# A change to a kernel

A Trainium2 kernel in raw Bass. Each change is traced through the code before it is run; then its result is given, and at the end why.

## The inputs

From the reference program:

~~~python
D_MODEL = 1024
BATCH = 1
SEQ = 256
DEPTH = 2
ATTN_HEADS = 8
ATTN_HEAD_DIM = 64
ATTN_WIDTH = ATTN_HEADS * ATTN_HEAD_DIM
IDX_HEADS = 4
IDX_HEAD_DIM = 64
MAX_TOPK = 256
Q_BLOCK = 128
HGRN_HEADS = 4
HGRN_KEY_DIM = 128
HGRN_VAL_DIM = 128
HGRN_F_WIDTH = HGRN_HEADS * HGRN_KEY_DIM
HGRN_WIDTH = HGRN_HEADS * HGRN_VAL_DIM
HGRN_CHUNK = 64
D_FF = -(-8 * D_MODEL // (3 * 256)) * 256
ROPE_THETA = 10000.0
EPS = 1e-6
IN_WIDTHS = (ATTN_WIDTH, ATTN_WIDTH, ATTN_WIDTH,
             IDX_HEADS * IDX_HEAD_DIM, IDX_HEAD_DIM, IDX_HEADS,
             HGRN_F_WIDTH, HGRN_F_WIDTH, HGRN_WIDTH, HGRN_WIDTH,
             D_MODEL, D_MODEL)
D_IN = sum(IN_WIDTHS)
DEPTH_2 = 1
D_MIX = D_MODEL
ATTN_WIDTH_2 = D_MIX // 2
HEAD_DIM = 64
N_HEADS = ATTN_WIDTH_2 // HEAD_DIM
CONV_WIDTH = D_MIX - ATTN_WIDTH_2
CONV_GROUPS = CONV_WIDTH // HEAD_DIM
CONV_K = 31
D_IN_2 = 3 * ATTN_WIDTH_2 + N_HEADS + 2 * CONV_WIDTH
D_FF_2 = int(math.ceil((8 * D_MODEL / 3) / 256) * 256)
def setup_inputs(seed=0):
    out = dict(first_inputs(seed))
    for name, value in second_inputs(seed + 1).items():
        if name != "x":
            out[name + "_2"] = value
    return out
def setup_inputs(seed=0):
    import zlib
    import numpy as np
    out = dict(_drawn_inputs(seed))
    spreads = {}
    factors = {'norm_mix': 4.07,
     'norm_ffn': 4.4,
     'q_norm': 8.0,
     'k_norm': 8.0,
     'hgrn_norm': 8.0,
     'hgrn_lower_bound': 6.234,
     'conv_b_2': 64.0,
     'conv_ln_g_2': 37.312,
     'conv_ln_b_2': 200.0,
     'mix_pre_g_2': 13.019,
     'mix_post_g_2': 34.224,
     'ffn_pre_g_2': 27.312,
     'ffn_post_g_2': 36.6,
     'ada_b_2': 4.0}
    for name, (base, spread) in spreads.items():
        noise = np.random.default_rng([zlib.crc32(name.encode()), seed]).standard_normal(out[name].shape)
        drawn = base * np.exp(spread * noise) if base else spread * noise
        out[name] = __import__('jax').numpy.asarray(drawn.astype(out[name].dtype))
    for name, factor in factors.items():
        out[name] = (out[name] * factor).astype(out[name].dtype)
    return out
~~~

## The kernel

This version passes the check below. Parts that the changes do not touch are left out, as marked.

~~~python
import math
from contextlib import ExitStack
import numpy as np
import concourse.bass as bass
from concourse import mybir
F32 = mybir.dt.float32
F32R = mybir.dt.float32r
I32 = mybir.dt.int32
U8 = mybir.dt.uint8
ALU = mybir.AluOpType
ACT = mybir.ActivationFunctionType
AX = mybir.AxisListType.X
P = 128
D = 1024
T = 256
NT = T // P
KC = D // P
DH = 64
H = 8
# ... lines 20 to 23 left out
FF = 2816
FS = FF // 256
CONV_K = 31
SCALE = DH ** -0.5
# ... lines 28 to 33 left out
SPL = 3
UC = 256
# ... lines 36 to 41 left out
CCOLS = {"ident": (0, 128), "vis": (128, 256), "inv": (384, 32), "eps": (416, 1)}
# ... lines 43 to 56 left out
def plan_units():
    units = []
    for b in range(2):
        units += [("tw", b, "ix" + str(j), W_IQ, UC + IKW) for j in range(2)]
        for name, w, kind, n in (("aq", W_AQ, "tw", 2), ("ak", W_AK, "tw", 2), ("av", W_AV, "tw", 2),
                                 ("hf", W_HF, "fm", 2), ("hq", W_HQ, "fm", 2), ("hg", W_HG, "fm", 2),
                                 ("ga", W_GA, "fm", 2), ("hi", W_HI, "tw", 2)):
# ... lines 64 to 68 left out
        units += ffn_units(b)
    for name, w, kind in (("gate0", V_GATE, "fm"), ("val0", V_VAL, "fm"), ("f", V_F, "fm"),
                          ("gate1", V_GATE + UC, "fm"), ("val1", V_VAL + UC, "fm"),
# ... lines 72 to 83 stand in the diff
ADA_STEPS = sorted(set(ADA_STEP))
ADA_GROUPS = [[j for j in range(ADA_LAYER) if ADA_STEP[j] == i] for i in ADA_STEPS]
# ... lines 86 to 90 left out
for _m in range(len(UNITS)):
    LANDED.append((LANDED[_m - RAW] if _m >= RAW else 0) + 16 * dmas_of(_m))
# ... lines 93 to 99 stand in the diff
    kind, b, name = u[:3]
    if kind == "up":
# ... lines 102 to 109 stand in the diff
        if u[0] == "gate" and u[1] < 2 and u[2] == 0:
# ... lines 111 to 118 stand in the diff
        if u[0] == "tw" and e:
# ... lines 120 to 129 stand in the diff
                if bank in last:
                    free.append(last[bank])
                bank = (bank + 1) % 4
# ... lines 133 to 136 left out
BANKS, MOD_FREE = plan_banks()
def build(nc, a, out):
    base = (nc.sbuf_base + 31) // 32 * 32
    def at(name, shape, dt, off_kb):
        return nc.alloc_sbuf_tensor_at(name, shape, dt, offset=base + int(off_kb * 1024))[:]
    raw = [at(f"raw{i}", [P, 2048], F32, 8 * i) for i in range(RAW)]
    wh = [at(f"w_hi{i}", [P, 2048], F32R, 48 + 8 * i) for i in range(SPL)]
    wl = [at(f"w_lo{i}", [P, 2048], F32R, 72 + 8 * i) for i in range(SPL)]
    xT = at("xT", [P, KC, T], F32, 96)
    hh = at("h_hi", [P, KC, T], F32R, 104)
    hl = at("h_lo", [P, KC, T], F32R, 112)
    hn = at("h_norm", [P, KC, T], F32, 120)
# ... lines 149 to 151 left out
    rs = at("rstd", [P, T], F32, 198)
# ... lines 153 to 188 left out
    ya_h = at("ya_hi", [P, 4, T], F32R, 175)
    ya_l = at("ya_lo", [P, 4, T], F32R, 179)
# ... lines 191 to 204 left out
    sg = [at(f"silu_g{i}", [P, 512], F32, 183 + 2 * i) for i in range(2)]
    gu = at("gu", [P, 512], F32, 187)
    gu_h = [at(f"gu_hi{i}", [P, 2, T], F32R, 189 + 2 * i) for i in range(2)]
    gu_l = [at(f"gu_lo{i}", [P, 2, T], F32R, 193 + 2 * i) for i in range(2)]
# ... lines 209 to 211 left out
    yc_h = at("conv_out_hi", [P, 4, T], F32R, 148)
    yc_l = at("conv_out_lo", [P, 4, T], F32R, 155)
    sgate = at("conv_gate", [P, 2, T], F32, 192)
    lfa = at("f_abs", [8, T], F32, 152)
# ... lines 216 to 224 stand in the diff
        t = nc.alloc_sbuf_tensor_at(name, shape, dt, offset=top[0])[:]
# ... lines 226 to 231 left out
    ones = small("ones", [P, P])
# ... lines 233 to 242 left out
    mx = small("row_max", [P, NT, H])
    den = small("row_sum", [P, NT, H])
    cact = small("c_act", [P, KC])
    mod = small("mod", [P, 6, KC])
    gain = small("gain2", [P, 4, KC])
    flat_mod = mod.rearrange("p j c -> p (j c)")
    ones_r = at("ones_r", [P, P], F32R, 142)
    rs_t = small("rstd_of_token", [P, NT])
    sbias = at("shift_product", [P, 2, 2], F32, 146)
    assert top[0] <= nc.sbuf_usable_end, top[0] - nc.sbuf_usable_end
    ident = con[:, 0:P]
    vis = con[:, CCOLS["vis"][0]:CCOLS["vis"][0] + 256]
    inv = con[:, CCOLS["inv"][0]:CCOLS["inv"][0] + 32]
    eps = con[:, CCOLS["eps"][0]:CCOLS["eps"][0] + 1]
# ... lines 257 to 259 left out
    S = [nc.alloc_psum_tensor(f"stream{i}", [P, 512], F32)[:] for i in range(4)]
    A = [nc.alloc_psum_tensor(f"steps{i}", [P, 512], F32)[:] for i in range(4)]
    sem = nc.alloc_semaphore
    class Event:
        def __init__(self, name, n=1):
            self.sem, self.n, self.seen = sem(name), n, 0
        def at(self, b, i=0):
            return self.sem, b * self.n + i + 1
        def upto(self, b):
            return self.sem, (b + 1) * self.n
# ... lines 270 to 272 left out
        def step(self):
            self.count += 1
            self.last = (self.sem, self.count)
            return self.sem, 1
        def mark(self, event):
            event.seen += 1
            self.last = (event.sem, event.seen)
            return event.sem, 1
    landed = [sem(f"raw_landed{i}") for i in range(RAW)]
    ada_landed = [sem(f"ada_landed{i}") for i in range(2)]
    split_hi, split_lo, unit_done = sem("split_hi"), sem("split_lo"), sem("unit_done")
    def lo_at(m):
        return split_lo, m + 1
    ada_summed, ada_done = sem("ada_summed"), sem("ada_done")
    evac = {"act": sem("evac_by_act"), "dve": sem("evac_by_dve")}
# ... lines 288 to 291 left out
    n_sq, n_ms, n_rs, n_hn, n_hi, n_lo = (Event(n, k) for n, k in (
        ("norm_squares", 4), ("norm_sum", 1), ("norm_rstd", 1), ("norm_out", 4), ("norm_hi", 4), ("norm_lo", 4)))
    n_fold, p_fold = Event("norm_squares_folded", 4), Event("post_squares_folded", 4)
    p_sq, p_ms, p_rs = Event("post_squares", 4), Event("post_sum"), Event("post_rstd")
    x_hi, x_lo, n_rt, rt_set = Event("x_gained_hi", 4), Event("x_gained_lo", 4), Event("rstd_turned"), Event("rstd_of_token_set")
    sg_silu, d_part = Event("gate_silu_set", 2), Event("down_part", 3)
    x_new = Event("x_updated", 4)
    y_copied = Event("y2_copied", 4)
# ... lines 300 to 305 stand in the diff
    gains_set, ones_rounded = Event("gains_set"), Event("ones_rounded")
    sh_hi, sh_lo, v_sig, g_silu = (Event(n) for n in ("shift_hi", "shift_lo", "value_gate_set", "shifted_silu_set"))
    i_rot, i_t, iT_set = Event("index_rotated", 2), Event("index_transposed", 2), Event("index_T_set", 2)
# ... lines 309 to 312 left out
    a_lg, a_mx, a_ex, a_pt, a_pte, a_pv, a_y, a_yt, a_hi, a_lo = (Event(n, k) for n, k in (
        ("logits", 8), ("row_max_set", 2), ("probs_set", 2), ("probs_transposed", 6), ("probsT_set", 6),
        ("attended", 2), ("y_scaled", 2), ("y_transposed", 2), ("ya_hi_set", 2), ("ya_lo_set", 2)))
    r_k, r_m, r_lv, r_o, r_sq, r_var, r_rs, r_y, r_hi, r_lo, r_free, r_copy = (
        Event(n, k) for n, k in (
            ("keys_set", 1), ("decayed", 8),
            ("pair_products", 10), ("recurrence_out", 2), ("o_squares", 2), ("o_sum", 2), ("o_rstd", 2),
            ("yh_set", 1), ("yh_hi_set", 1), ("yh_lo_set", 1), ("pairs_taken", 5), ("blocks_copied", 3)))
# ... lines 321 to 326 left out
    f_gu, f_hi, f_lo = Event("gu_set", FS), Event("gu_hi_set", FS), Event("gu_lo_set", FS)
    evac["gu"] = f_gu.sem
    c_diag, c_tap, c_pe = Event("diagonals_set", 4), Event("last_chunk_summed"), Event("last_chunk_set")
    c_rows, v_set = Event("cum_rows_set"), Event("values_set")
    c_f, c_cum, c_conv, c_ms, c_mu, c_cen, c_sq, c_var, c_rs, c_aff, c_act, c_hi, c_lo = (
        Event(n, k) for n, k in (
            ("f_parts", 1), ("cum_set", 1), ("conv_set", 1), ("conv_sum", 1), ("conv_mean", 1),
            ("conv_centred", 1), ("conv_squares", 1), ("conv_var", 1), ("conv_rstd", 1), ("conv_affine", 4),
            ("conv_silu", 4), ("conv_hi_set", 4), ("conv_lo_set", 4)))
    def name_of(m):
        return UNITS[m][2]
# ... lines 338 to 352 stand in the diff
    def level_bank(i):
        return A[LEVEL_BANK[i]].rearrange("p (c q) -> p c q", c=RH)
# ... lines 355 to 370 left out
    def load(sp, m):
        slot, done = raw[m % RAW], landed[m % RAW]
        if m >= RAW:
            sp.wait_ge(*lo_at(m - RAW))
        kind, b, name, c, w = UNITS[m]
        if kind == "merge":
# ... lines 377 to 384 stand in the diff
            src = {"tm": "w_in", "tw": "w_in", "fm": "w_in", "out": "w_out", "gate": "w_ffn_in", "up": "w_ffn_in"}[kind]
            if b == 2:
                src = {"w_in": "w_in_2", "w_out": "w_o_2", "w_ffn_in": "w_ffn_in_2"}[src]
            ks = slice(0, KC) if kind != "tw" else slice(0, 4) if first_half(UNITS[m]) else slice(4, 8)
            sp.dma_start(slot[:, 0:held(m)].rearrange("p (k n) -> p k n", n=w),
                         block_cols(a[src], 0 if b == 2 else b, c, w)[:, ks, :]).then_inc(done, 16)
# ... lines 391 to 413 left out
    def _(pe):
        cur = [0]
        def three(dst, w_h, w_l, x_h, x_l, start, stop):
            pe.matmul(dst, w_h, x_h, start=start, stop=False, skip_group_check=True)
            pe.matmul(dst, w_h, x_l, start=False, stop=False, skip_group_check=True)
            return pe.matmul(dst, w_l, x_h, start=False, stop=stop, skip_group_check=True)
# ... lines 420 to 428 left out
        def first_merges(b):
# ... lines 430 to 432 left out
            for i in range(2):
                pe.wait_ge(*lo_at(m + i))
                for e, c in BANKS[m + i][1]:
                    pe.wait_ge(evac[e], c)
                merge_half(m + i, 0).then_inc(m_half.sem, 1)
# ... lines 438 to 450 stand in the diff
                lo = lo.rearrange("p (k n) -> p k n", k=n_k)
                pe.wait_ge(*lo_at(m))
                for e, c in BANKS[m][1]:
                    pe.wait_ge(evac[e], c)
# ... lines 455 to 473 left out
                elif kind == "tw":
                    k0 = 0 if first_half(UNITS[m]) else 4
                    for t, k in in_order(NT, 4):
# ... lines 477 to 480 left out
                        pe.matmul(dst, h_l[:, k0 + k, ts], hi[:, k, :], start=False, stop=False)
                        mm = pe.matmul(dst, h_h[:, k0 + k, ts], lo[:, k, :], start=False, stop=k0 + k == KC - 1)
                elif kind == "merge":
# ... lines 484 to 498 stand in the diff
                    pe.wait_ge(*f_lo.at(b, name))
                    for n in range(KC):
                        for k in range(2):
                            ws = (slice(None), k, slice(P * n, P * n + P))
# ... lines 503 to 505 left out
                        if name == FS - 1 and n in (1, 3, 5):
                            mm.then_inc(d_part.sem, 1)
                else:
                    for n, k in in_order(w // P, KC):
# ... lines 510 to 517 stand in the diff
                                   k == 0 and (n == 0 or own or not by_pair), k == KC - 1)
                        if between and n and k % 2:
                            between(k // 2)
                mm.then_inc(unit_done, 1)
# ... lines 522 to 546 left out
        def norm_sum(ni):
# ... lines 548 to 550 left out
            mm.then_inc(n_ms.sem, 1)
        def square_sum(ni, j):
            pe.wait_ge(*n_sq.at(ni, j))
            for k in (2 * j, 2 * j + 1):
# ... lines 555 to 565 stand in the diff
            return {2 * j: [x_lo.at(ni, j)] for j in pairs}
        def transposes(dst_banks, src, ev, chunks):
# ... lines 568 to 573 left out
        def attend(b, qt, free):
            n_s = P * (qt + 1)
            qs = slice(P * qt, P * qt + P)
            B = A
# ... lines 578 to 616 left out
        def last_chunk():
# ... lines 618 to 620 left out
            for j in range(CONV_K):
# ... lines 622 to 624 left out
                    pe.wait_ge(*c_diag.at(0, j // 8))
# ... lines 626 to 682 stand in the diff
            stream(1)
            pe.wait_ge(*n_rs.at(2 * b + 1))
            stream(3)
            stream(2, normed(2 * b + 1))
            for i in range(2, FS):
                if i - 2 in ADA_STEPS:
                    modulation(b, ADA_STEPS.index(i - 2))
                stream(3 if i < FS - 1 else 2)
# ... lines 691 to 830 left out
        first = attend(2, 0, [evacuated(unit(2, "k1"))])
# ... lines 832 to 843 left out
        next(second)
# ... lines 845 to 866 stand in the diff
        lane = Lane("act_lane")
        cur = [0]
# ... lines 869 to 872 left out
        def f(out_, in_, func, **kw):
            return act.activation(out_, in_, func, **kw)
# ... lines 875 to 882 left out
        def step():
            cur[0] += 1
        def split_ahead():
            split(cur[0] - 1 + SPL)
        def tick(n=1):
            for _ in range(n):
                step()
                split_ahead()
        def here():
            return cur[0] - 1
# ... lines 893 to 897 left out
        def b2(m):
            return bank(m).rearrange("p (c t) -> p c t", c=2)
        def rstd(dst, src, n, ev_in, ev_out, load=True):
            if load:
                act.preload_act_table_set("natural_log_exp_and_others")
            act.wait_ge(*ev_in)
            f(dst, src, ACT.Ln, scale=1.0 / n, bias=eps[0:dst.shape[0], :]).then_inc(*lane.step())
            act.wait_ge(*lane.last)
            f(dst, dst, ACT.Exp, scale=-0.5).then_inc(*lane.mark(ev_out))
        def shift_hi(i):
            f(xs_h[:, :, T:T + 2], mod[:, 3 * i, :].unsqueeze(2).broadcast_to([P, KC, 2]), ACT.Copy).then_inc(*lane.mark(sh_hi))
        def shifted_in(dst, m, func, event):
            act.wait_ge(*evacuated(m))
            for c in range(2):
                ins = f(dst[:, c, :], dst[:, c, :], func, bias=sbias[:, 0, c:c + 1])
                ins.then_inc(*(lane.mark(event) if c else lane.step()))
        def gained_hi(ni, g, j):
            dst = xg_h if ni < 4 else xs_h[:, :, 0:T]
            for k in (2 * j, 2 * j + 1):
                ins = f(dst[:, k, :], xT[:, k, :], ACT.Copy, scale=g(k))
                ins.then_inc(*(lane.mark(x_hi) if k % 2 else lane.step()))
        def square(ni, j):
            f(hn[:, 2 * j:2 * j + 2, :], xT[:, 2 * j:2 * j + 2, :], ACT.Square).then_inc(*lane.mark(n_sq))
        def normed_hi(ni):
            for j in range(4):
                act.wait_ge(*n_hn.at(ni, j))
                if ni < 4:
                    f(hh[:, 2 * j:2 * j + 2, :], hn[:, 2 * j:2 * j + 2, :], ACT.Copy).then_inc(*lane.mark(n_hi))
                else:
# ... lines 927 to 963 stand in the diff
            act.wait_ge(*a_mx.at(b, qt))
            for h in range(H):
                scale = qsc[:, H * qt + h:H * qt + h + 1] if b < 2 else SCALE
                ins = f(pr[:, h, 0:n_s], pr[:, h, 0:n_s], ACT.Exp, scale=scale, bias=mx[:, qt, h:h + 1],
                        accum_out=den[:, qt, h:h + 1])
# ... lines 969 to 983 left out
            src = (B[3] if qt == 0 else B[1]).rearrange("p (c q) -> p c q", c=4)
            f(ya_h[:, :, P * qt:P * qt + P], src, ACT.Copy).then_inc(*lane.mark(a_hi))
            yield
# ... lines 987 to 1000 stand in the diff
                    f(sg[i % 2], sg[i % 2], ACT.Silu).then_inc(*lane.mark(sg_silu))
                    if i == 0:
                        normed_hi(2 * b + 1)
                else:
                    unit_in()
                    if i >= 2:
                        act.wait_ge(*f_gu.at(b, i - 2))
                    f(sg[i % 2], bank(here()), ACT.Silu).then_inc(*emptied())
                tick()
                act.wait_ge(*f_gu.at(b, i))
                if i >= 2:
# ... lines 1012 to 1020 stand in the diff
# ... lines 1021 to 1023 left out
                        f(ada_h[:, j % 4, :], ada_sum[:, j % 4, :], ACT.Copy).then_inc(ada_hi, 1)
# ... lines 1025 to 1027 left out
        def wide_evac(dst, c=0):
# ... lines 1029 to 1252 left out
        f(lfa, z, ACT.Abs, bias=bf).then_inc(*lane.step())
        act.wait_ge(*lane.last)
        f(lfa, lfa, ACT.Exp, scale=-1.0).then_inc(*lane.step())
        act.wait_ge(*lane.last)
        f(lfa, lfa, ACT.Ln, bias=1.0).then_inc(*lane.mark(c_f))
# ... lines 1258 to 1267 left out
        for i, dst in enumerate((qa, ka)):
# ... lines 1269 to 1277 left out
        first, second = attend(2, 0), attend(2, 1)
# ... lines 1279 to 1287 left out
        next(first)
        next(second)
# ... lines 1290 to 1321 stand in the diff
        cur = [0]
        tt, ts_, stt = dve.tensor_tensor, dve.tensor_scalar, dve.scalar_tensor_tensor
# ... lines 1324 to 1333 left out
        def step():
            cur[0] += 1
        def split_ahead(behind=(0,)):
            for n in behind:
                split(cur[0] - 1 + SPL - n)
        def tick(n=1):
            for _ in range(n):
                step()
                split_ahead()
        def here():
            return cur[0] - 1
# ... lines 1345 to 1349 left out
        def fold(j, squares, done):
            dve.wait_ge(*squares)
            tt(hn[:, 2 * j, :], hn[:, 2 * j, :], hn[:, 2 * j + 1, :], ALU.add).then_inc(*lane.mark(done))
        def shift_lo(i):
            dve.wait_ge(*sh_hi.at(i))
            tt(xs_l[:, :, T:T + 2], mod[:, 3 * i, :].unsqueeze(2).broadcast_to([P, KC, 2]),
               xs_h[:, :, T:T + 2].bitcast(F32), ALU.subtract).then_inc(*lane.mark(sh_lo))
        def shifted_evac(dst, i, done):
            unit_in()
            for c in range(2):
                tt(dst[:, c, :], bank(here(), c)[:, 0:T], rs, ALU.mult).then_inc(*lane.step())
            for c in range(2):
                ins = dve.tensor_copy(sbias[:, i, c:c + 1], bank(here(), c)[:, T:T + 1])
                ins.then_inc(*(emptied() if c and done else lane.step()))
        def gained_lo(ni, g, j):
            hi, lo = (xg_h, xg_l) if ni < 4 else (xs_h[:, :, 0:T], xs_l[:, :, 0:T])
            dve.wait_ge(*x_hi.at(ni, j))
            for k in (2 * j, 2 * j + 1):
                ins = stt(lo[:, k, :], xT[:, k, :], g(k), hi[:, k, :].bitcast(F32), ALU.mult, ALU.subtract)
                ins.then_inc(*(lane.mark(x_lo) if k % 2 else lane.step()))
# ... lines 1370 to 1376 left out
        def normalise(ni, g, shift=None):
            def low(j):
                dve.wait_ge(*n_hi.at(ni, j))
                if shift:
                    for k in (2 * j, 2 * j + 1):
                        ins = stt(hl[:, k, :], hn[:, k, :], shift(k), hh[:, k, :].bitcast(F32), ALU.add, ALU.subtract)
                        ins.then_inc(*(lane.mark(n_lo) if k % 2 else lane.step()))
                    return
                tt(hl[:, 2 * j:2 * j + 2, :], hn[:, 2 * j:2 * j + 2, :], hh[:, 2 * j:2 * j + 2, :].bitcast(F32),
                   ALU.subtract).then_inc(*lane.mark(n_lo))
            dve.wait_ge(*n_rs.at(ni))
            for k in range(KC):
                ins = stt(hn[:, k, :], xT[:, k, :], g(k), rs, ALU.mult, ALU.mult)
                ins.then_inc(*(lane.mark(n_hn) if k % 2 else lane.step()))
                if k % 2 and k > 1:
                    low(k // 2 - 1)
            low(3)
# ... lines 1394 to 1476 left out
        def attend(b, qt, bias):
            n_s = P * (qt + 1)
            B = A
# ... lines 1480 to 1543 left out
        def feed_forward(b):
            if b < 2:
                dve.wait_ge(*cact_set.at(0))
# ... lines 1547 to 1557 stand in the diff
                        dve.wait_ge(*n_rs.at(2 * b + 1))
                    scaled_evac(sg[i % 2].rearrange("p (c t) -> p c t", c=2))
# ... lines 1560 to 1562 left out
                if late:
                    dve.wait_ge(*sg_silu.at(b, i))
# ... lines 1565 to 1586 stand in the diff
                tt(gu_l[i % 2].rearrange("p c t -> p (c t)"), gu,
                          gu_h[i % 2].rearrange("p c t -> p (c t)").bitcast(F32), ALU.subtract).then_inc(*lane.mark(f_lo))
# ... lines 1589 to 1600 left out
        def mixer(b):
# ... lines 1602 to 1737 left out
            for j in range(4):
# ... lines 1739 to 1743 left out
                tt(x, A[j], x, ALU.add).then_inc(*lane.mark(x_new))
                if j:
                    gained_lo(2 * b + 2, next_gain, j - 1)
# ... lines 1747 to 1764 stand in the diff
            tt(m, b0, b1, ALU.max).then_inc(*lane.step())
            dve.wait_ge(*lane.last)
            tt(lbt[:, 0, :], b0, m, ALU.subtract).then_inc(*lane.step())
            tt(lbt[:, 1, :], b1, m, ALU.subtract).then_inc(*lane.mark(lb_max))
# ... lines 1769 to 1878 left out
        first, second = (attend(2, qt, vis[:, T - P * (qt + 1):T]) for qt in range(NT))
# ... lines 1880 to 1900 left out
        dve.wait_ge(*c_rs.at(0))
        for c in range(4):
            stt(cv[:, c, :], cv[:, c, :], pc("ln_g", c), rs, ALU.mult, ALU.mult).then_inc(*lane.mark(c_aff))
# ... lines 1904 to 1933 stand in the diff
        return np.ascontiguousarray(x).reshape(-1, P).T
# ... lines 1935 to 1937 left out
    parts = [cols(i[n]) for n in ("norm_mix", "norm_ffn", "hgrn_norm", "hgrn_lower_bound", "mix_pre_g_2",
# ... lines 1939 to 1980 left out
~~~

## The check

Each version is built for the chip and then run in the instruction-level simulator with its race detector on. The run must end, and the outputs must be finite and agree with the reference within bounds. A version can fail by a data race, a semaphore race, a deadlock, NaN or inf, wrong values, a read of memory that it has not written, or a refusal by the build. The simulator fills memory that was never written with NaN and refuses most reads of bytes that still belong to an earlier tile.

## Change 1, to the kernel above

~~~diff
--- before.py
+++ after.py
@@ -72,12 +72,12 @@
                           ("q0", V_Q, "fm"), ("q1", V_Q + UC, "fm"), ("k0", V_K, "fm"), ("k1", V_K + UC, "fm"),
                           ("v0", V_V, "tm"), ("v1", V_V + UC, "tm")):
         units.append((kind, 2, name, w, UC if name != "f" else P))
-    units += [("out", 2, j, UC * j, UC) for j in range(4)]
+    units += [("tout", 2, j, 0, 0) for j in range(4)]
     units += ffn_units(2)
     return units
 UNITS = plan_units()
 U0 = {b: min(n for n, u in enumerate(UNITS) if u[1] == b) for b in range(3)}
-UOUT = {b: min(n for n, u in enumerate(UNITS) if u[:2] == ("out", b)) for b in range(3)}
+UOUT = {b: min(n for n, u in enumerate(UNITS) if u[0] in ("out", "tout") and u[1] == b) for b in range(3)}
 UFF = {b: min(n for n, u in enumerate(UNITS) if u[:2] == ("gate", b)) for b in range(3)}
 ADA_LAYER = 12
 ADA_STEP = (1, 2, 3, 3, 4, 5, 5, 6, 6, 7, 8, 8)
@@ -93,7 +93,7 @@
 def scaled_after(u):
     return u[1] < 2 and (u[2] in ("ix0", "ix1", "aq0", "aq1", "ak0", "ak1") or u[0] in ("gate", "up") and u[2] < 2)
 def shifted(u):
-    return u[1] == 2 and (u[2] in ("gate0", "val0") or u[0] in ("gate", "up") and u[2] == 0)
+    return u[1] == 2 and u[2] in ("gate0", "val0")
 def first_half(u):
     return u[0] == "tw" and u[2][-1] == "0"
 def evac_engine(u):
@@ -102,8 +102,7 @@
         return "gu"
     if kind == "merge" or (kind == "out" and b < 2) or (kind == "gate" and scaled_after(u)) or name in ("val0", "val1", "f") or shifted(u):
         return "dve"
-    return None if kind == "down" or first_half(u) else "act"
-TURN_FREE = []
+    return None if kind in ("down", "tout") or first_half(u) else "act"
 def plan_banks():
     count, bank, last, out, free_at = {"act": 0, "dve": 0, "gu": 0}, 0, {}, [], []
     for u in UNITS:
@@ -111,8 +110,6 @@
             free_at.append(last[3])
             last[3] = ("mod", len(ADA_GROUPS) * (u[1] + 1))
         e = evac_engine(u)
-        if u[:3] == ("gate", 2, 2):
-            TURN_FREE.append(last[3])
         banks, free = [], []
         if e:
             count[e] += 1
@@ -120,10 +117,8 @@
             banks = out[-1][0]
             for x in banks:
                 last[x] = (e, count[e])
-        elif e or first_half(u):
+        elif e or first_half(u) or u[0] == "tout":
             for _ in range(2 if u[0] in ("merge", "tw") or shifted(u) else 1):
-                if bank == 3 and u[0] in ("gate", "up") and u[1] == 2 and u[2] >= 2:
-                    bank = 0
                 if bank == 3 and u[0] in ("gate", "up") and u[1] < 2:
                     bank = 0
                 banks.append(bank)
@@ -216,9 +211,10 @@
     lfm = at("f_min", [8, T], F32, 153)
     y2 = at("y2", [P, KC, T], F32, 128)
     ytmp = at("y2_term", [P, 2, T], F32, 136)
-    yg = at("y_gained", [P, 4, 512], F32, 128)
-    x_tm = at("x_tm", [P, 4, 512], F32, 144)
-    gain_row = at("gain_row", [P, 2, 512], F32, 152)
+    x_tm = at("x_tm", [P, 4, 512], F32, 128)
+    yg = at("y_gained", [P, 4, 512], F32, 136)
+    gain_row = [at("mixer_gain_row", [P, 2, 512], F32, 144), at("ffn_gain_row", [P, 2, 512], F32, 152)]
+    xn = at("x_tm_normed", [P, 4, 512], F32, 167)
     gain_diag = at("gain_diagonal", [P, KC, P], F32, 160)
     top = [base + 199 * 1024]
     def small(name, shape, dt=F32):
@@ -300,6 +296,8 @@
     x2_new = Event("x2_updated", 4)
     g_diag, g_row, g_set = Event("gain_diagonals_set"), Event("gain_rows", 2), Event("gain_rows_set", 2)
     x_turned, x_set, o_sq2, o_rs2 = Event("x_turned", 4), Event("x_tm_set", 4), Event("out_squares", 4), Event("out_rstd", 2)
+    x_scaled = Event("x_tm_scaled_by_act")
+    p_part, x_rs, x_norm, h_turned = Event("out_part", 3), Event("x_tm_rstd", 2), Event("x_tm_normed_set", 2), Event("h_turned", 4)
     ada_hi, ada_lo = sem("ada_hi"), sem("ada_lo")
     ada_read = Event("modulation_read", len(ADA_GROUPS))
     evac["mod"] = ada_read.sem
@@ -338,15 +336,18 @@
     def unit(b, name):
         return next(m for m, u in enumerate(UNITS) if u[1] == b and u[2] == name and u[0] in ("tm", "tw", "fm"))
     def ncols(m):
-        return {"down": UC, "merge": UC}.get(UNITS[m][0], UNITS[m][4])
+        return {"down": UC, "merge": UC, "tout": UC}.get(UNITS[m][0], UNITS[m][4])
     def held(m):
-        return 2048 if UNITS[m][0] in ("down", "merge") else (4 if UNITS[m][0] == "tw" else KC) * ncols(m)
+        return 2048 if UNITS[m][0] in ("down", "merge", "tout") else (4 if UNITS[m][0] == "tw" else KC) * ncols(m)
     def bank(m, i=0):
         return S[BANKS[m][0][i]]
     def evacuated(m):
         return evac[evac_engine(UNITS[m])], BANKS[m][2]
     HEAD_ORDER = (0, 2, 1, 3, 4, 6, 5, 7)
     conv_bank = bank(UOUT[2] + 3)
+    turn_bank = [bank(UOUT[2] + j) for j in range(3)]
+    row_bank = [turn_bank[1:3], [turn_bank[2], conv_bank]]
+    sum_x, rest_x, rs_x = den[:, 0, 4:8], den[:, 1, 2:4], mx[:, 0, 0:2]
     def logit_bank(B, h):
         c = (h // 2) % 2
         return B[h % 2 + 2 * (h // 4)][:, T * c:T * c + T]
@@ -377,8 +378,8 @@
             half = slot.rearrange("p (k n) -> p k n", n=UC)
             sp.dma_start(half[:, 0:4, :], block_cols(a["w_proj_attn"], b, c, w)).then_inc(done, 16)
             sp.dma_start(half[:, 4:8, :], block_cols(a["w_proj_hgrn"], b, c, w)).then_inc(done, 16)
-        elif kind == "down":
-            src = a["w_ffn_out"][b] if b < 2 else a["w_ffn_out_2"][0]
+        elif kind in ("down", "tout"):
+            src = a["w_ffn_out"][b] if b < 2 else a["w_ffn_out_2"][0] if kind == "down" else a["w_o_2"][0]
             sp.dma_start(slot.rearrange("p (k n) -> p k n", n=D),
                          src.rearrange("(k p) n -> p k n", p=P)[:, 2 * name:2 * name + 2, :]).then_inc(done, 16)
         else:
@@ -438,13 +439,22 @@
             pe.wait_ge(*r_lo.at(b))
             for i in range(2):
                 merge_half(m + i, 1).then_inc(unit_done, 1)
+        def turned(hi, lo, x_h, x_l, k0, first, part):
+            for j in range(4):
+                ts, ws = slice(P * (j // 2), P * (j // 2) + P), slice(512 * (j % 2), 512 * (j % 2) + 512)
+                for k in range(2):
+                    mm = three(A[j], x_h[:, k0 + k, ts], x_l[:, k0 + k, ts], hi[:, k, ws], lo[:, k, ws], first and k == 0,
+                               part is not None and k == 1)
+                if part and j < 3:
+                    mm.then_inc(part.sem, 1)
+            return mm
         def stream(count, before=None, between=None):
             for _ in range(count):
                 m = cur[0]
                 cur[0] += 1
                 kind, b, name, _, _ = UNITS[m]
                 w = ncols(m)
-                n_k = {"down": 2, "tw": 4}.get(kind, KC)
+                n_k = {"down": 2, "tout": 2, "tw": 4}.get(kind, KC)
                 hi = wh[m % SPL][:, 0:held(m)]
                 lo = wl[m % SPL][:, 0:held(m)]
                 hi = hi.rearrange("p (k n) -> p k n", k=n_k)
@@ -484,15 +494,12 @@
                     for half in range(2):
                         mm = merge_half(m, half)
                 elif kind == "down" and b == 2:
-                    g_h, g_l = gu_h[name % 2], gu_l[name % 2]
                     pe.wait_ge(*f_lo.at(b, name))
-                    for j in range(4):
-                        ts, ws = slice(P * (j // 2), P * (j // 2) + P), slice(512 * (j % 2), 512 * (j % 2) + 512)
-                        for k in range(2):
-                            mm = three(A[j], g_h[:, k, ts], g_l[:, k, ts], hi[:, k, ws], lo[:, k, ws], name == 0 and k == 0,
-                                       name == FS - 1 and k == 1)
-                        if name == FS - 1 and j < 3:
-                            mm.then_inc(d_part.sem, 1)
+                    mm = turned(hi, lo, gu_h[name % 2], gu_l[name % 2], 0, name == 0, d_part if name == FS - 1 else None)
+                elif kind == "tout":
+                    y_h, y_l, k0 = (ya_h, ya_l, 2 * name) if name < 2 else (yc_h, yc_l, 2 * name - 4)
+                    pe.wait_ge(*(a_lo.upto(2) if name < 2 else c_lo.at(0, k0 + 1)))
+                    mm = turned(hi, lo, y_h, y_l, k0, name == 0, p_part if name == 3 else None)
                 elif kind == "down":
                     ready(0)
                     g_h, g_l = gu_h[name % 2], gu_l[name % 2]
@@ -510,8 +517,6 @@
                         ready(k)
                         ws = (slice(None), k, slice(P * n, P * n + P))
                         x_h, x_l, kk = h_h, h_l, k
-                        if kind == "out" and b == 2:
-                            x_h, x_l, kk = (ya_h, ya_l, k) if k < 4 else (yc_h, yc_l, k - 4)
                         own = shifted(UNITS[m])
                         dst = bank(m, n)[:, 0:T + 2] if own else bank(m)[:, T * n:T * n + T]
                         mm = three(dst, hi[ws], lo[ws], x_h[:, kk, :], x_l[:, kk, :],
@@ -555,11 +560,6 @@
                 mm = pe.matmul(A[0][:, 0:T], ones, hn[:, k, :], start=k == 0, stop=k == KC - 1)
             if j == 3:
                 mm.then_inc(n_ms.sem, 1)
-        def post_sum(i):
-            for j in range(4):
-                pe.wait_ge(*p_fold.at(i, j))
-                mm = pe.matmul(A[0][:, 0:T], ones, hn[:, 2 * j, :], start=j == 0, stop=j == 3)
-            mm.then_inc(p_ms.sem, 1)
         def normed(ni, pairs=range(4)):
             return {2 * j: [n_lo.at(ni, j)] for j in pairs}
         def gained(ni, pairs=range(4)):
@@ -626,57 +626,41 @@
                 mm = pe.matmul(conv_bank[:, 0:T], diag[j], upad[:, 3, j:j + T], start=j == 0, stop=j == CONV_K - 1)
             mm.then_inc(c_tap.sem, 1)
             yield
-        def out_block(m, k, n, x_h, x_l, kk):
-            ws = (slice(None), k, slice(P * n, P * n + P))
-            hi = wh[m % SPL].rearrange("p (k n) -> p k n", k=KC)
-            lo = wl[m % SPL].rearrange("p (k n) -> p k n", k=KC)
-            return three(bank(m)[:, T * n:T * n + T], hi[ws], lo[ws], x_h[:, kk, :], x_l[:, kk, :], k == 0 and n == 0,
-                         k == KC - 1)
-        def first_outs():
-            m = cur[0]
-            cur[0] += SPL
-            pe.wait_ge(*a_lo.upto(2))
-            for i in range(SPL):
-                pe.wait_ge(*lo_at(m + i))
-                for e, c in BANKS[m + i][1]:
-                    pe.wait_ge(evac[e], c)
-                for n in range(2):
-                    for k in range(4):
-                        out_block(m + i, k, n, ya_h, ya_l, k)
-            for i in range(SPL):
-                for k in range(4):
-                    if i == 0:
-                        pe.wait_ge(*c_lo.at(0, k))
-                    for n in range(2):
-                        mm = out_block(m + i, 4 + k, n, yc_h, yc_l, k)
-                mm.then_inc(unit_done, 1)
-        def gain_rows():
-            pe.wait_ge(*g_diag.at(0))
+        def gain_rows(i):
+            pe.wait_ge(*g_diag.at(i))
+            if i == 0:
+                pe.wait_ge(*x_set.at(0, 2))
             for c in range(KC):
-                mm = pe.matmul(A[2 + c // 4][:, P * (c % 4):P * (c % 4) + P], ones, gain_diag[:, c, :], start=True, stop=True)
+                mm = pe.matmul(row_bank[i][c // 4][:, P * (c % 4):P * (c % 4) + P], ones, gain_diag[:, c, :], start=True, stop=True)
                 if c % 4 == 3:
                     mm.then_inc(g_row.sem, 1)
         def turn_x(j):
-            if j == 0:
-                pe.wait_ge(evac[TURN_FREE[0][0]], TURN_FREE[0][1])
+            if j < 3:
+                for e, c in BANKS[UOUT[2] + j][1]:
+                    pe.wait_ge(evac[e], c)
             else:
-                pe.wait_ge(*x_set.at(0, j - 1))
-            pe.wait_ge(*x2_new.at(0, 3))
+                pe.wait_ge(*x_set.at(0, 0))
             for c in range(4):
-                mm = pe.transpose(S[3][:, P * c:P * c + P], xT[:, 4 * (j % 2) + c, P * (j // 2):P * (j // 2) + P], ident)
+                mm = pe.transpose(turn_bank[j % 3][:, P * c:P * c + P], xT[:, 4 * (j % 2) + c, P * (j // 2):P * (j // 2) + P],
+                                  ident)
             mm.then_inc(x_turned.sem, 1)
+        def turn_h(t):
+            pe.wait_ge(*x_norm.at(0, t))
+            if t:
+                pe.wait_ge(*x_scaled.at(0))
+            for k in range(KC):
+                mm = pe.transpose(A[k // 2][:, T * (k % 2) + P * t:T * (k % 2) + P * t + P],
+                                  xn[:, 2 * t + k // 4, P * (k % 4):P * (k % 4) + P], ident)
+                if t and k % 2:
+                    mm.then_inc(h_turned.sem, 1)
         def feed_forward(b):
             if b == 2:
-                pe.wait_ge(*sh_lo.at(1))
-                stream(1, gained(5), between=lambda j: square_sum(5, j))
+                turn_h(0)
+                turn_h(1)
+                stream(1, normed(5))
                 stream(1)
-                stream(2, normed(5))
-                pe.wait_ge(*g_set.upto(0))
-                stream(2)
-                for i in range(1, FS - 1):
-                    if 2 <= i < 6:
-                        turn_x(i - 2)
-                    stream(3)
+                pe.wait_ge(*g_set.upto(1))
+                stream(3 * FS - 2)
                 return
             stream(1, gained(2 * b + 1))
             norm_sum(2 * b + 1)
@@ -845,22 +829,23 @@
         next(taps)
         next(taps)
         next(second)
+        for j in range(3):
+            turn_x(j)
         pe.wait_ge(*c_pe.at(0))
         pe.wait_ge(*c_conv.at(0))
         for k in range(4):
             mm = pe.matmul(conv_bank[:, T:2 * T], ones, cv[:, k, :], start=k == 0, stop=k == 3)
         mm.then_inc(c_ms.sem, 1)
         next(second)
+        turn_x(3)
         pe.wait_ge(*c_sq.at(0))
         for k in range(4):
             mm = pe.matmul(conv_bank[:, 0:T], ones, scr[:, k, :], start=k == 0, stop=k == 3)
         mm.then_inc(c_var.sem, 1)
         next(second)
-        first_outs()
-        pe.wait_ge(*c_rs.at(0))
-        stream(1)
-        post_sum(0)
-        gain_rows()
+        gain_rows(0)
+        stream(4)
+        gain_rows(1)
         feed_forward(2)
     @block.scalar
     def _(act):
@@ -927,37 +912,64 @@
                     for k in (2 * j, 2 * j + 1):
                         ins = f(hh[:, k, :], hn[:, k, :], ACT.Identity, bias=mod[:, 3 * (ni - 4), k:k + 1])
                         ins.then_inc(*(lane.mark(n_hi) if k % 2 else lane.step()))
-        def gain_evac(i):
-            act.wait_ge(*g_row.at(0, i))
-            f(gain_row[:, i, :], A[2 + i], ACT.Copy).then_inc(*lane.mark(g_set))
-        def out_rstd():
-            ss, rest = den[:, 0, 0:4], den[:, 1, 0:2]
+        def diagonal_gains(i):
+            for c in range(KC):
+                ins = f(gain_diag[:, c, :], ident, ACT.Copy, scale=gain[:, 2 + i, c:c + 1])
+                ins.then_inc(*(lane.mark(g_diag) if c == KC - 1 else lane.step()))
+        def rows_in(i):
+            for n in range(2):
+                act.wait_ge(*g_row.at(i, n))
+                f(gain_row[i][:, n, :], row_bank[i][n], ACT.Copy).then_inc(*lane.mark(g_set))
+        def x_turned_in(j):
+            act.wait_ge(*x_turned.at(0, j))
+            f(x_tm[:, j, :], turn_bank[j % 3], ACT.Copy).then_inc(*lane.mark(x_set))
+        def row_factor(dst, sums, rest, t, event):
+            act.wait_ge(*lane.last)
+            f(rest[:, t:t + 1], sums[:, 2 * t:2 * t + 1], ACT.Identity, scale=1.0 / D, bias=eps).then_inc(*lane.step())
+            act.wait_ge(*lane.last)
+            f(dst[:, t:t + 1], sums[:, 2 * t + 1:2 * t + 2], ACT.Ln, scale=1.0 / D, bias=rest[:, t:t + 1]).then_inc(*lane.step())
+            act.wait_ge(*lane.last)
+            f(dst[:, t:t + 1], dst[:, t:t + 1], ACT.Exp, scale=-0.5).then_inc(*lane.mark(event))
+        def out_squares(j, ready):
+            act.wait_ge(*ready)
+            f(hn[:, 2 * j:2 * j + 2, :].rearrange("p c t -> p (c t)"), A[j], ACT.Square, accum_out=den[:, 0, j:j + 1])\
+                .then_inc(*lane.mark(o_sq2))
+        def out_factor(t):
+            row_factor(rs_t, den[:, 0, 0:4], den[:, 1, 0:2], t, o_rs2)
+        def x_squares(j):
+            act.wait_ge(*x2_new.at(0, j))
+            f(hn[:, 2 * j:2 * j + 2, :].rearrange("p c t -> p (c t)"), x_tm[:, j, :], ACT.Square, accum_out=sum_x[:, j:j + 1])\
+                .then_inc(*lane.step())
+        def mixer_out():
+            end = (unit_done, UOUT[2] + 4)
+            act.preload_act_table_set("natural_log_exp_and_others")
+            out_squares(0, p_part.at(0, 0))
+            out_squares(1, p_part.at(0, 1))
+            out_factor(0)
+            out_squares(2, p_part.at(0, 2))
+            x_squares(0)
+            out_squares(3, end)
+            out_factor(1)
+            x_squares(1)
+            row_factor(rs_x, sum_x, rest_x, 0, x_rs)
+            x_squares(2)
+            x_squares(3)
+            row_factor(rs_x, sum_x, rest_x, 1, x_rs)
+            act.wait_ge(*lane.last)
+            f(xn[:, 2, :], x_tm[:, 2, :], ACT.Copy, scale=rs_x[:, 1:2]).then_inc(*lane.mark(x_scaled))
+            for j in range(4):
+                act.wait_ge(*h_turned.at(0, j))
+                for k in (2 * j, 2 * j + 1):
+                    ins = f(hh[:, k, :], A[j][:, T * (k % 2):T * (k % 2) + T], ACT.Identity, scale=gain[:, 1, k:k + 1],
+                            bias=mod[:, 3, k:k + 1])
+                    ins.then_inc(*(lane.mark(n_hi) if k % 2 else lane.step()))
+            rows_in(1)
+        def final_out():
             act.preload_act_table_set("natural_log_exp_and_others")
             for j in range(4):
-                t = j // 2
-                act.wait_ge(*(d_part.at(2, j) if j < 3 else (unit_done, len(UNITS))))
-                f(hn[:, 2 * j:2 * j + 2, :].rearrange("p c t -> p (c t)"), A[j], ACT.Square, accum_out=ss[:, j:j + 1])\
-                    .then_inc(*lane.mark(o_sq2))
-                act.wait_ge(*lane.last)
-                if j % 2 == 0:
-                    f(rest[:, t:t + 1], ss[:, j:j + 1], ACT.Identity, scale=1.0 / D, bias=eps).then_inc(*lane.step())
-                else:
-                    f(rs_t[:, t:t + 1], ss[:, j:j + 1], ACT.Ln, scale=1.0 / D, bias=rest[:, t:t + 1]).then_inc(*lane.step())
-                    act.wait_ge(*lane.last)
-                    f(rs_t[:, t:t + 1], rs_t[:, t:t + 1], ACT.Exp, scale=-0.5).then_inc(*lane.mark(o_rs2))
-        def post(i, src):
-            for j in range(4):
-                ins, ready, ev = src(j)
-                if j == 3:
-                    act.preload_act_table_set("natural_log_exp_and_others")
-                act.wait_ge(*ready)
-                f(hn[:, 2 * j:2 * j + 2, :], ins, ACT.Square).then_inc(*lane.mark(p_sq))
-                f(y2[:, 2 * j:2 * j + 2, :], ins, ACT.Copy).then_inc(*(ev or lane.mark(y_copied)))
-                if ev:
-                    lane.last = (ev[0], BANKS[UOUT[2] + j][2])
-                    if j < 3:
-                        tick()
-            rstd(rs, A[0][:, 0:T], D, p_ms.at(i), p_rs, load=False)
+                out_squares(j, d_part.at(2, j) if j < 3 else (unit_done, len(UNITS)))
+                if j % 2:
+                    out_factor(j // 2)
         def attend(b, qt):
             n_s = P * (qt + 1)
             B = A
@@ -987,14 +999,9 @@
         def feed_forward(b):
             if b < 2:
                 f(ones_r, ones, ACT.Copy).then_inc(*lane.mark(ones_rounded))
-            if b == 2:
-                rstd(rs, A[0][:, 0:T], D, n_ms.at(5), n_rs, load=False)
-                normed_hi(5)
             for i in range(FS):
                 tick()
-                if shifted(UNITS[here()]):
-                    shifted_in(sg[i].rearrange("p (c t) -> p c t", c=2), here(), ACT.Silu, g_silu)
-                elif scaled_after(UNITS[here()]):
+                if scaled_after(UNITS[here()]):
                     if i == 0:
                         rstd(rs, A[0][:, 0:T], D, n_ms.at(2 * b + 1), n_rs)
                     act.wait_ge(*evacuated(here()))
@@ -1012,9 +1019,6 @@
                     act.wait_ge(unit_done, UFF[b] + 3 * (i - 2) + 5)
                 f(gu_h[i % 2].rearrange("p c t -> p (c t)"), gu, ACT.Copy).then_inc(f_hi.sem, 1)
                 lane.last = f_hi.at(b, i)
-                if b == 2 and 3 <= i < 7:
-                    act.wait_ge(*x_turned.at(0, i - 3))
-                    f(x_tm[:, i - 3, :], S[3], ACT.Copy).then_inc(*lane.mark(x_set))
                 if b < 2 and i - 1 in ADA_STEPS:
                     for j in ADA_GROUPS[ADA_STEPS.index(i - 1)]:
                         n = ADA_LAYER * b + j + 1
@@ -1290,32 +1294,29 @@
         act.wait_ge(*c_tap.at(0))
         f(cv[:, 3, :], conv_bank[:, 0:T], ACT.Identity, bias=pc("conv_b", 3)).then_inc(*lane.mark(c_pe))
         next(second)
+        for j in range(3):
+            x_turned_in(j)
+        act.wait_ge(*gains_set.at(1))
         act.wait_ge(*c_ms.at(0))
         f(rs, conv_bank[:, T:2 * T], ACT.Copy, scale=1.0 / 512).then_inc(*lane.mark(c_mu))
         act.wait_ge(*c_cen.at(0))
         f(scr, cv, ACT.Square).then_inc(*lane.mark(c_sq))
+        x_turned_in(3)
+        diagonal_gains(0)
         rstd(rs, conv_bank[:, 0:T], 512, c_var.at(0), c_rs)
         next(second)
+        rows_in(0)
         for c in range(4):
             act.wait_ge(*c_aff.at(0, c))
             f(cv[:, c, :], cv[:, c, :], ACT.Silu, bias=pc("ln_b", c)).then_inc(*lane.mark(c_act))
             act.wait_ge(*lane.last)
             f(yc_h[:, c, :], cv[:, c, :], ACT.Copy).then_inc(*lane.mark(c_hi))
-        act.wait_ge(*gains_set.at(1))
-        for c in range(KC):
-            ins = f(gain_diag[:, c, :], ident, ACT.Copy, scale=gain[:, 3, c:c + 1])
-            ins.then_inc(*(lane.mark(g_diag) if c == KC - 1 else lane.step()))
-        post(0, lambda j: (b2(UOUT[2] + j), (unit_done, UOUT[2] + j + 1), (evac["act"], 1)))
-        shift_hi(1)
-        for j in range(4):
-            act.wait_ge(*x2_new.at(0, j))
-            gained_hi(5, lambda k: gain[:, 1, k:k + 1], j)
-            square(5, j)
-            if j in (1, 2):
-                gain_evac(j - 1)
+        diagonal_gains(1)
+        tick(3)
+        mixer_out()
         tick()
         feed_forward(2)
-        out_rstd()
+        final_out()
     @block.vector
     def _(dve):
         lane = Lane("dve_lane")
@@ -1547,11 +1548,6 @@
             for i in range(FS):
                 step()
                 late = scaled_after(UNITS[here()])
-                shift = shifted(UNITS[here()])
-                if shift:
-                    dve.wait_ge(*n_rs.at(5))
-                    shifted_evac(sg[i].rearrange("p (c t) -> p c t", c=2), 0, True)
-                    normalise(5, lambda k: gain[:, 1, k:k + 1], lambda k: mod[:, 3, k:k + 1])
                 split_ahead()
                 if late:
                     if i == 0:
@@ -1565,22 +1561,13 @@
                     s3 = sg[i % 2].rearrange("p (c t) -> p c t", c=2)
                     tt(s3, s3, rs.unsqueeze(1).broadcast_to([P, 2, T]), ALU.mult).then_inc(*lane.step())
                     dve.wait_ge(*lane.last)
-                elif not shift:
+                else:
                     dve.wait_ge(evac["act"], BANKS[here() - 1][2])
                 unit_in()
                 if i:
                     dve.wait_ge(*f_hi.at(b, i - 1))
                     dve.wait_ge(*f_lo.at(b, i - 1))
-                if shift:
-                    g3 = gu.rearrange("p (c t) -> p c t", c=2)
-                    shifted_evac(g3, 1, False)
-                    dve.wait_ge(*lane.last)
-                    dve.wait_ge(*g_silu.at(0))
-                    for c in range(2):
-                        ins = stt(g3[:, c, :], g3[:, c, :], sbias[:, 1, c:c + 1], sg[i][:, T * c:T * c + T], ALU.add, ALU.mult)
-                        ins.then_inc(*(lane.mark(f_gu) if c else lane.step()))
-                else:
-                    tt(gu, bank(here()), sg[i % 2], ALU.mult).then_inc(*lane.mark(f_gu))
+                tt(gu, bank(here()), sg[i % 2], ALU.mult).then_inc(*lane.mark(f_gu))
                 dve.wait_ge(*f_hi.at(b, i))
                 if i >= 2:
                     dve.wait_ge(unit_done, UFF[b] + 3 * (i - 2) + 5)
@@ -1747,18 +1734,6 @@
             gained_lo(2 * b + 2, next_gain, 3)
             squares_folded(2 * b + 2)
             split_ahead()
-        def post(i, g):
-            dve.wait_ge(*p_rs.at(i))
-            for c in range(KC):
-                if c % 2 == 0 and c:
-                    dve.wait_ge(*lane.last)
-                stt(ytmp[:, c % 2, :], y2[:, c, :], g(c), rs, ALU.mult, ALU.mult).then_inc(*lane.step())
-                if c % 2:
-                    dve.wait_ge(*lane.last)
-                    x = xT[:, c - 1:c + 1, :]
-                    tt(x, x, ytmp, ALU.add).then_inc(*lane.mark(x2_new))
-                    if i == 0 and c > 1:
-                        gained_lo(5, lambda k: gain[:, 1, k:k + 1], c // 2 - 1)
         def setup_lb():
             b0, b1 = pc("lb", 0, 4), pc("lb", 4, 4)
             m = lbt[:, 3, :]
@@ -1904,30 +1879,49 @@
         for c in range(4):
             dve.wait_ge(*c_hi.at(0, c))
             tt(yc_l[:, c, :], cv[:, c, :], yc_h[:, c, :].bitcast(F32), ALU.subtract).then_inc(*lane.mark(c_lo))
-        for j in range(4):
-            if j < 3:
-                tick()
-            fold(j, p_sq.at(0, j), p_fold)
-        shift_lo(1)
-        post(0, lambda c: gain[:, 2, c:c + 1])
-        gained_lo(5, lambda k: gain[:, 1, k:k + 1], 3)
-        tick()
-        feed_forward(2)
-        dve.wait_ge(*x_set.upto(0))
-        def gained_out(j):
-            dve.wait_ge(*o_sq2.at(0, j))
-            tt(yg[:, j, :], A[j], gain_row[:, j % 2, :], ALU.mult).then_inc(*lane.step())
+        def gained_out(i, j):
+            dve.wait_ge(*g_set.at(i, j % 2))
+            dve.wait_ge(*o_sq2.at(i, j))
+            tt(yg[:, j, :], A[j], gain_row[i][:, j % 2, :], ALU.mult).then_inc(*lane.step())
             return lane.last
-        def finished(j, gained):
-            dve.wait_ge(*o_rs2.at(0, j // 2))
+        def finished(i, j, gained):
+            dve.wait_ge(*o_rs2.at(i, j // 2))
             dve.wait_ge(*gained)
             stt(x_tm[:, j, :], yg[:, j, :], rs_t[:, j // 2:j // 2 + 1], x_tm[:, j, :], ALU.mult, ALU.add)\
                 .then_inc(*lane.mark(x2_new))
-        parts = [gained_out(j) for j in range(3)]
-        finished(0, parts[0])
-        parts.append(gained_out(3))
+        tick(2)
+        step()
+        dve.wait_ge(*x_set.upto(0))
+        parts = [gained_out(0, 0), gained_out(0, 1)]
+        for j in range(2):
+            finished(0, j, parts[j])
+        parts += [gained_out(0, 2), gained_out(0, 3)]
+        for j in range(2, 4):
+            finished(0, j, parts[j])
+        dve.wait_ge(*x_rs.at(0, 0))
+        for j in range(2):
+            ins = ts_(xn[:, j, :], x_tm[:, j, :], rs_x[:, 0:1], None, ALU.mult)
+            ins.then_inc(*(lane.mark(x_norm) if j else lane.step()))
+        dve.wait_ge(*x_rs.at(0, 1))
+        dve.wait_ge(*lane.last)
+        ts_(xn[:, 3, :], x_tm[:, 3, :], rs_x[:, 1:2], None, ALU.mult).then_inc(*lane.mark(x_norm))
+        for j in range(4):
+            dve.wait_ge(*h_turned.at(0, j))
+            for k in (2 * j, 2 * j + 1):
+                ts_(hn[:, k, :], A[j][:, T * (k % 2):T * (k % 2) + T], gain[:, 1, k:k + 1], mod[:, 3, k:k + 1], ALU.mult, ALU.add)\
+                    .then_inc(*lane.step())
+            dve.wait_ge(*lane.last)
+            dve.wait_ge(*n_hi.at(5, j))
+            tt(hl[:, 2 * j:2 * j + 2, :], hn[:, 2 * j:2 * j + 2, :], hh[:, 2 * j:2 * j + 2, :].bitcast(F32), ALU.subtract)\
+                .then_inc(*lane.mark(n_lo))
+        split_ahead()
+        tick()
+        feed_forward(2)
+        parts = [gained_out(1, j) for j in range(3)]
+        finished(1, 0, parts[0])
+        parts.append(gained_out(1, 3))
         for j in range(1, 4):
-            finished(j, parts[j])
+            finished(1, j, parts[j])
     ctx.close()
 def _params(i):
     def cols(x):
~~~

### Trace

1. Hunks in order.
- Plan: four `tout` units replace layer 2's `out`. `gate`/`up` 0 stop being shifted. `evac_engine` gives None for `tout`, `TURN_FREE` goes, and so does the bank-3 skip for b=2.
- SBUF: `x_tm` at 128, `yg` at 136, two gain rows at 144 and 152, `xn` at 167. New events and `turn_bank`, `row_bank`, `sum_x`, `rest_x`, `rs_x`.
- Load and PE: `tout` takes 2 K-chunks of `w_o_2`. `turned` writes A[0..3]. `turn_x` moves earlier, `turn_h` is added, and `gain_rows(i)` runs twice.
- ACT: `diagonal_gains`, `rows_in`, `x_turned_in`, `mixer_out`, `final_out`.
- DVE: `gained_out(i, j)`, `finished(i, j)`, `xn` scaling, then an h loop reading A[j]. The shifted path and `post` are removed.

2. Do units and loads match? `tout` names are 0..3, and `[:, 2 * name:2 * name + 2, :]` covers k 0..7. `held` is 2048 = 2*1024, which fills the slot. Names 0 and 1 read `ya` at k0 = 0, 2; names 2 and 3 read `yc` at 0, 2 and wait `c_lo.at(0, 1)` and `c_lo.at(0, 3)`. These indices agree. PE's feed-forward count is 1+1+31 = 33 = 3*11.

3. Are the splits in time? ACT `tick(3)` splits UOUT+3, +4, +5. DVE `tick(2)` splits +3 and +4; its `step()` defers +5 to the later `split_ahead()`, and `tick()` makes +6. PE needs +3 for `p_part` and +4 for gate0, both split before DVE waits on the mixer. Unit +5 (up0) comes after `n_lo`, and DVE splits it right after those marks. No cycle appears here.

4. Banks of S. The four `tout` units take four successive banks. `turn_x(0..2)` wait on their plan frees. `turn_x(3)` reuses `turn_bank[0]` after `x_set.at(0, 0)`. `gain_rows(0)` writes turn_bank[1] and [2] after `x_set.at(0, 2)` = 3, so copies 0..2 are done. `gain_rows(1)` writes turn_bank[2] and conv_bank behind `g_diag.at(1)`, which ACT marks after `rows_in(0)` and after the conv rstd read. Gate0 uses turn_bank[0] and up0 turn_bank[1]. Gate1 and up1 come after `g_set.upto(1)` = 4. Those banks are protected although `tout` has no evacuation count.

5. `gain_diag` is rewritten by `diagonal_gains(1)`. Could PE still be reading it? `rows_in(0)` has awaited both `g_row` counts, and the second is on the last matmul, so the rewrite is ordered.

6. Does the earlier issue cycle? PE waits `c_pe`, and ACT marks it before `x_turned_in(0)`. ACT waits `x_turned` 1..3, which PE produces before that wait. ACT then waits `gains_set.at(1)`; the DVE line that marks it is left out. ACT's `x_turned_in(3)` follows `c_sq`, while PE's `turn_x(3)` precedes the `c_sq` wait. `gain_rows(0)` precedes `stream(4)` and needs only `diagonal_gains(0)` and `x_set`. Nothing printed closes a cycle.

7. A banks in the mixer. `turned` starts after `a_lo.upto(2)`, the end of attention's evacuation. A[0]'s last matmul bumps `p_part` to 1, A[1] to 2, A[2] to 3; A[3] uses unit_done. ACT squares A[j] and marks `o_sq2`. DVE's `gained_out` waits `o_sq2.at(i, j)` before it reads A[j]. That wait separates the two readers as well as following PE.

8. Statistics. `row_factor` for t=0 uses sums 0 and 1, for t=1 sums 2 and 3. It waits `lane.last` before each dependent op. `x_squares(0)` is a lane step, and the later wait on `x_squares(1)`'s step covers it. `sum_x` is den[:,0,4:8], `rest_x` den[:,1,2:4], and the output sums den[:,0,0:4] with rest den[:,1,0:2]: all disjoint. Attention's use of `den` ends before `a_lo`.

9. Mixer cross-waits. ACT: squares 0, 1, factor 0, squares 2, then `x2_new` 1. DVE: gained 0, 1, finished 0 after `o_rs2` 1. The count arrives. DVE's gained 3 waits `o_sq2` 4, which ACT reaches after x_squares(0). Then `x2_new` 2, 3, 4 and both `x_rs` marks follow. No deadlock.

10. `xn`. DVE writes 0 and 1 after `x_rs` 1, which implies ACT saw `x2_new` 2, so DVE's own x_tm writes are complete. DVE writes 3 after `x_rs` 2; ACT writes 2 and marks `x_scaled`. `turn_h(0)` waits `x_norm` 1, `turn_h(1)` waits 2 plus `x_scaled`. All four parts are covered, and A's former readers have finished by `x_norm` 1, since DVE passed gained 3 and ACT's squares.

11. `h_turned` is bumped at t=1 for k=1,3,5,7, giving 1..4 for A[0..3]. Who reads each bank?
ACT: `act.wait_ge(*h_turned.at(0, j))`, then `f(hh[:, k, :], A[j][...], ACT.Identity, ...)`.
DVE: `dve.wait_ge(*h_turned.at(0, j))`, then `ts_(hn[:, k, :], A[j][...], ...)`.
Does anything order them? DVE's `dve.wait_ge(*n_hi.at(5, j))` stands after its two PSUM reads and protects only the subtraction. ACT has no wait on DVE's lane. For j=0 both waits open at count 1: both engines read A[0], columns 0:256 and then 256:512, on all 128 partitions. For j=2 ACT may lead, yet nothing forces it. For j=3 DVE's wait on `n_hi` of j=2 leaves ACT free to be in A[3] when DVE enters.
The Trainium skill's page "PSUM — Partial Sum Buffer" states that ScalarE and VectorE reading one bank and quadrant together collide, reads against reads included, with wrong data for the readers. This is an unordered bank conflict. It would be harmless to a checker that counts only pairs with a write.

12. Remaining places. DVE's hn writes follow ACT's square writes through `x_rs` 2. `n_hi` and `n_lo` gain 4 each, so the `at(5, j)` counts are right. ffn_gain_row 152..156 overlaps `yc_l` 155..159, but `rows_in(1)` runs after unit_done of the last tout. mixer_gain_row overlaps `sbias` at 146, whose use ended with the early projections. `x_tm` at 128 and `gain_diag` at 160 are written while attention still runs; the tenants there are left out, so nothing is concluded. The final part uses g_set 3, 4, o_sq2 5..8, o_rs2 3, 4, all produced.

13. Weighing. Counts, splits, S banks and arithmetic close. The one open pair is ACT and DVE reading A[j] after the same `h_turned` count, an overlap reached first at j=0 on practically any schedule. The forecast is a PSUM bank conflict, with real doubt about whether read against read is reported; otherwise the version would be expected to pass.

Verdict before the run: it fails with a data race (chance of passing: 46 in 100).

### Result

The version failed with a data race.

~~~text
PsumBankConflict: PSUM bank conflict (core 0): Activation READ(steps0) and the earlier DVE READ(steps0) both use PSUM bank 4, partitions 0-31, and nothing orders them: the earlier instruction is DVE instruction #1237 and engine Activation is only synchronized with DVE instructions through #1235.
Prior Instruction I-13421 : DVE TensorScalarPtr out=[dt.float32@h_norm_64_set+256:[[2048, 128], [1, 256]]] in=[dt.float32@steps0_set+256:[[512, 128], [1, 256]], dt.float32@gain2_200_set+9:[[32, 128], [1, 1]], dt.float32@mod_199_set+25:[[48, 128], [1, 1]]] op0=AluOpType.mult reverse0=False op1=AluOpType.add reverse1=False apply_transpose=False is_tensor_scalar_addr=False is_scalar_tensor_tensor=False is_tensor_tensor_scan=False negate_second_output=False  update:S[dve_lane]++1
Current Instruction I-10850 : ACT Activation wait:S[h_turned]>=1 out=[dt.float32r@h_hi_62_set:[[2048, 128], [1, 256]]] in=[dt.float32@steps0_set:[[512, 128], [1, 256]], dt.float32@mod_199_set+24:[[48, 128], [1, 1]], dt.float32@gain2_200_set+8:[[32, 128], [1, 1]], 0] func=ActivationFunctionType.Identity  update:S[act_lane]++1
~~~

## Trying a fix

Step 11 found this: bank 4 is `A[0]`; DVE #1237 is the `k` = 1 `ts_` (`steps0`+256, `gain2`+9), and I-10850 is ACT's `k` = 0 read, released by `h_turned` >= 1 and synchronized only through #1235. DVE's reads must follow `n_hi`.

~~~diff
--- before.py
+++ after.py
@@ -1908,9 +1908,9 @@
         for j in range(4):
             dve.wait_ge(*h_turned.at(0, j))
+            dve.wait_ge(*n_hi.at(5, j))
             for k in (2 * j, 2 * j + 1):
                 ts_(hn[:, k, :], A[j][:, T * (k % 2):T * (k % 2) + T], gain[:, 1, k:k + 1], mod[:, 3, k:k + 1], ALU.mult, ALU.add)\
                     .then_inc(*lane.step())
             dve.wait_ge(*lane.last)
-            dve.wait_ge(*n_hi.at(5, j))
             tt(hl[:, 2 * j:2 * j + 2, :], hn[:, 2 * j:2 * j + 2, :], hh[:, 2 * j:2 * j + 2, :].bitcast(F32), ALU.subtract)\
                 .then_inc(*lane.mark(n_lo))
~~~

`n_hi` is marked on ACT's second read of `A[j]`, so DVE enters each bank only after ACT has left it, for all four `j`. ACT needs nothing from DVE inside this loop, so no cycle arises, and no count changes. The subtraction still follows the same wait. The remaining risk is a second fault behind the first, most likely an SBUF tenant in left-out lines under `x_tm`, `xn` or `gain_diag`. Chance of passing: 80 in 100.

The patched version passed the check.

The patched version passed, though it was not run on a chip. The patch cures the fault: DVE enters `A[j]` only after ACT's second read of it, marked on `n_hi`. It gives up the overlap of the two engines on one bank; ACT may still go ahead to `A[j + 1]`. The SBUF tenants named in the forecast were a guess at left-out lines, and no such fault appeared.

## Why change 1 failed

The rule that decides is in the message and on the Trainium skill's page "PSUM — Partial Sum Buffer": two engines must not access one bank and quadrant together, reads against reads included. The same page measures such read pairs on trn2 as raising `PSUM_COLLISION` and mostly returning wrong data, so on a chip the two reads would raise that error and could return wrong data whenever they overlap. Before the change, `normalise` built the normed rows in SBUF `hn`, and ACT read them there after `n_hn`, so the pair shared no PSUM bank.

The trace in hindsight. The forecast was right, and step 11 decided it. The result settles the doubt in steps 11 and 13 about whether read against read is reported: it is. Step 6 left the marking of `gains_set.at(1)` to a left-out line. Steps 7 and 8 rest on left-out lines for the end of attention's use of the A banks and `den`, step 12 for the use of `sbias` and the tenants under `x_tm` and `gain_diag`. The patched version leaves all of these in place and passed.

To carry over. When a change lets two engines access one PSUM bank on the same 32-partition quadrant, read or write, look for a wait that orders them and stands before the second one's access; neither disjoint columns nor read-only access makes the pair safe.
